# A change to a kernel

A Trainium2 kernel in raw Bass. Each change is traced through the code before it is run; then its result is given, and at the end why.

## The inputs

From the reference program:

~~~python
D_MODEL = 1024
BATCH = 1
SEQ = 1024
DEPTH = 1
MIX_WIDTH = D_MODEL
GLA_WIDTH = MIX_WIDTH // 2
POOL_WIDTH = MIX_WIDTH - GLA_WIDTH
GLA_HEADS = 4
GLA_DV = GLA_WIDTH // GLA_HEADS
GLA_DK = GLA_DV // 2
GLA_KEY_WIDTH = GLA_HEADS * GLA_DK
GLA_GATE_RANK = 16
GLA_TAU = 16.0
GLA_CHUNK = 64
POOL_WINDOWS = (2, 4, 8, 16)
POOL_GROUPS = len(POOL_WINDOWS)
POOL_GROUP_WIDTH = POOL_WIDTH // POOL_GROUPS
PEER_HEADS = 8
PEER_NKEYS = 128
PEER_EXPERTS = PEER_NKEYS * PEER_NKEYS
PEER_QDIM = 256
PEER_HALF = PEER_QDIM // 2
PEER_TOPK = 16
PEER_TOKEN_BLOCK = 128
N_MOD = 6
EPS = 1e-6
IN_SIZES = (GLA_KEY_WIDTH, GLA_KEY_WIDTH, GLA_WIDTH, GLA_WIDTH, GLA_GATE_RANK, GLA_GATE_RANK, POOL_WIDTH)
IN_COLS = sum(IN_SIZES)
IN_SPLITS = tuple(int(s) for s in np.cumsum(IN_SIZES)[:-1])
kernel_name = "hybrid_gla_pool_peer_encoder_layer"
_drawn_inputs = setup_inputs
def setup_inputs(seed: int = 0) -> dict:
    key = jax.random.key(seed)
    ks = jax.random.split(key, 24)
    L, D = DEPTH, D_MODEL
    f32 = jnp.float32
    def nrm(k, shape, scale):
        return jax.random.normal(k, shape, f32) * scale
    def gain(k, shape):
        return 1.0 + 0.01 * jax.random.normal(k, shape, f32)
    return {
        "x": jax.random.normal(ks[0], (BATCH, SEQ, D), f32),
        "c": jax.random.normal(ks[1], (BATCH, D), f32),
        "w_mod": nrm(ks[2], (L, D, N_MOD * D), 0.5 * D ** -0.5),
        "b_mod": nrm(ks[3], (L, N_MOD * D), 0.01),
        "g_pre_mix": gain(ks[4], (L, D)),
        "g_post_mix": gain(ks[5], (L, D)),
        "w_in": nrm(ks[6], (L, D, IN_COLS), D ** -0.5),
        "w_alpha_f": nrm(ks[7], (L, GLA_GATE_RANK, GLA_KEY_WIDTH), GLA_GATE_RANK ** -0.5),
        "b_alpha_f": nrm(ks[8], (L, GLA_KEY_WIDTH), 0.01),
        "w_alpha_b": nrm(ks[9], (L, GLA_GATE_RANK, GLA_KEY_WIDTH), GLA_GATE_RANK ** -0.5),
        "b_alpha_b": nrm(ks[10], (L, GLA_KEY_WIDTH), 0.01),
        "g_gla_head": gain(ks[11], (L, GLA_WIDTH)),
        "w_pool": nrm(ks[12], (L, POOL_GROUPS, POOL_GROUP_WIDTH, POOL_GROUP_WIDTH), POOL_GROUP_WIDTH ** -0.5),
        "pool_scale": gain(ks[13], (L, POOL_WIDTH)),
        "w_out": nrm(ks[14], (L, MIX_WIDTH, D), MIX_WIDTH ** -0.5),
        "g_pre_ffn": gain(ks[15], (L, D)),
        "g_post_ffn": gain(ks[16], (L, D)),
        "w_peer_q": nrm(ks[17], (L, D, PEER_HEADS * PEER_QDIM), D ** -0.5),
        "peer_sub_keys": nrm(ks[18], (L, PEER_HEADS, 2, PEER_NKEYS, PEER_HALF), PEER_HALF ** -0.5),
        "peer_u": nrm(ks[19], (L, PEER_EXPERTS, D), D ** -0.5),
        "peer_v": nrm(ks[20], (L, PEER_EXPERTS, D), PEER_HEADS ** -0.5),
    }
def setup_inputs(seed=0):
    import zlib
    import numpy as np
    out = dict(_drawn_inputs(seed))
    spreads = {}
    factors = {'g_pre_mix': 2.835,
     'g_post_mix': 3.119,
     'b_alpha_f': 7.443,
     'b_alpha_b': 6.528,
     'g_gla_head': 4.303,
     'pool_scale': 3.539,
     'g_post_ffn': 8.0}
    for name, (base, spread) in spreads.items():
        noise = np.random.default_rng([zlib.crc32(name.encode()), seed]).standard_normal(out[name].shape)
        drawn = base * np.exp(spread * noise) if base else spread * noise
        out[name] = jnp.asarray(drawn.astype(out[name].dtype))
    for name, factor in factors.items():
        out[name] = (out[name] * factor).astype(out[name].dtype)
    return out
~~~

## The kernel

This version passes the check below. Parts that the changes do not touch are left out, as marked.

~~~python
from contextlib import ExitStack
import numpy as np
import concourse.bass as bass
from concourse import mybir
F32 = mybir.dt.float32
F32R = mybir.dt.float32r
U32 = mybir.dt.uint32
ALU = mybir.AluOpType
ACT = mybir.ActivationFunctionType
AX = mybir.AxisListType.X
P = 128
D = 1024
S = 1024
KC = D // P
TT = S // P
HALF = 512
N_MOD = 6
EPS = 1e-6
GLA_HEADS, GLA_DK, GLA_DV = 4, 64, 128
# ... lines 20 to 25 left out
PAD = WINDOWS[-1] // 2
# ... lines 27 to 33 left out
GATHERED = 4
LATE = TT - EARLY
DENSE = TT - GATHERED
DTOK = DENSE * P
# ... lines 38 to 40 left out
TURN = 8
# ... lines 42 to 45 left out
TOPK_TILES = TT - HEAD_TILES
HEADS_STAGES = ((0, 1), (2, 3), (4, 5, 6), (7, 8, 9), (10, 11), (12,))
HEADS_LAST = len(HEADS_STAGES)
STEP_STAGES = ((0, 1), (2,), (3,), (4, 5), (6, 7), (8, 9), (10,), (11,), (12,))
PAIR_STEPS = len(STEP_STAGES)
SOFTMAX_AT = PAIRS_OF_HEADS * PAIR_STEPS
TOPK_FROM, TOPK_PERIOD = 7, 40
BATCH = 8
GTOK = 2 * BATCH
GROUP = 8
GATE_BATCHES = P // BATCH
GATE_STEPS = GATE_BATCHES + 1
GATES_FROM, GATES_EVERY = 46, 3
GATES_BEFORE = lambda m: len([s for s in range(DENSE * GATE_STEPS) if s % GATE_STEPS and GATES_FROM + GATES_EVERY * s < m])
EARLY_BATCHES, EARLY_BLOCKS = GATES_BEFORE(N + 2), (GATES_BEFORE(N) + 1) // 2
# ... lines 61 to 67 stand in the diff
LEAD = (1.5, 2.5)
VECS = [("b_mod", N_MOD * KC), ("g_pre_mix", KC), ("g_post_mix", KC), ("b_alpha_f", PAIRS),
        ("b_alpha_b", PAIRS), ("g_gla_head", GLA_HEADS), ("pool_scale", 4), ("g_pre_ffn", KC), ("g_post_ffn", KC)]
VCOL = {}
for _name, _n in VECS:
    VCOL[_name] = (sum(n for _, n in VCOL.values()), _n)
NVEC = sum(n for _, n in VECS)
MOD_TILES = N_MOD * KC
MOD_FIRST = 2 * KC
MOD_AT, MOD_GROUP = (3, 4, 5, 7, 8, 10, 11), 5
QKRP = 12
EXP_AT, SCAN_AT, SCANS_BY = (3, 6), (6, 9), 9
# ... lines 80 to 85 left out
def tile_product(pe, acc, w_hi, w_lo, a_hi, a_lo, halves=(0, 1), chunks=range(KC)):
    for k in chunks:
        wh, wl = w_hi[:, k * P:(k + 1) * P], w_lo[:, k * P:(k + 1) * P]
        for w, a, first, last in ((wh, a_hi, k == 0, False), (wh, a_lo, False, False), (wl, a_hi, False, k == KC - 1)):
            for half in halves:
                cols = slice(half * HALF, (half + 1) * HALF)
                done = pe.matmul(acc[:, cols], w, a[:, k, cols], start=first, stop=last)
# ... lines 93 to 96 left out
def layer(nc, t_in, out):
    g = Layer(nc, t_in, out)
    with ExitStack() as ctx:
        def sem(name):
            return ctx.enter_context(nc.semaphore(name))
        def small(name, shape, dt=F32):
            return ctx.enter_context(nc.sbuf_tensor(name, shape, dt))
        g.sem = sem
        g.x1_d = nc.dram_tensor("x1_d", (TT, P, D), F32, kind="Internal").ap()
# ... lines 106 to 119 left out
        g.gate_rows = small("gate_rows", [P, 2, D])
        g.ssq = small("ssq", [P, 4 * TT])
        g.rstd = small("rstd", [P, 4 * TT])
# ... lines 123 to 133 left out
        with nc.psum_tensor("mix0", [P, D], F32) as mix0, nc.psum_tensor("mix1", [P, D], F32) as mix1:
            g.mps = [mix0, mix1]
            mix_out(g)
            experts(g)
def mod_column(g, dve, col, w):
    return dve.scalar_tensor_tensor(w, w, 1.0, g.silu_row[:], ALU.mult, ALU.mult, accum_out=g.mod[:, bass.ds(col, 1)])
def modulation(g):
    nc, i = g.nc, g.i
    x = g.at("x", 0, [P, TT, D])
    pairs = [g.at(f"w_mod{s}", kb, [P, 2, D]) for s, kb in enumerate((32, 40, 48, 56, 92, 116))]
    w_mod = [pairs[k % len(pairs)] for k in range(KC)]
    hf = [g.at(f"hf{s}", 104 + 4 * s, [P, S]) for s in range(2)]
    junk = g.at("junk_a", 112, [P, D])
# ... lines 147 to 151 left out
    def sem(name):
        g.early_sems.append(g.early.enter_context(nc.semaphore(name)))
        return g.early_sems[-1]
    consts_in, vecs_in, c_in = sem("consts_in"), sem("vecs_in"), sem("c_in")
    x_in = [sem(f"x_in{t}") for t in range(TT)]
# ... lines 157 to 162 left out
    g.w_hi = [g.at(f"w_hi{s}", kb, [P, D], F32R) for s, kb in enumerate((76, 80, 24))]
    g.w_lo = [g.at(f"w_lo{s}", kb, [P, D], F32R) for s, kb in enumerate((84, 88, 28))]
# ... lines 165 to 171 left out
    def sync(sp):
# ... lines 173 to 176 left out
        for t in range(TT):
# ... lines 178 to 191 left out
    def scalar(act):
# ... lines 193 to 195 left out
        for n, tiles in enumerate(XN_GROUPS):
            for t in tiles[1:]:
# ... lines 198 to 200 left out
                act.activation(junk[:], x[:, t, :], ACT.Square, accum_out=g.ssq[:, t:t + 1]).then_inc(ssq_ready, 1)
# ... lines 202 to 205 left out
            cols = slice(tiles[0], tiles[-1] + 1)
            act.activation(g.rstd[:, cols], g.ssq[:, cols], ACT.Sqrt, scale=1.0 / D, bias=g.eps[:]).then_inc(root_ready, 1)
# ... lines 208 to 220 left out
    def vector(dve):
# ... lines 222 to 225 left out
        def finish_columns(k):
            dve.drain()
            dve.tensor_scalar(g.mod[:, k:k + 1], g.mod[:, k:k + 1], g.vec("b_mod")[:, k:k + 1], None, ALU.add)
            dve.tensor_scalar(g.scale1[:, k:k + 1], g.mod[:, KC + k:KC + k + 1], shift_scale[:, k:k + 1],
                              g.vec("g_pre_mix")[:, k:k + 1], ALU.add, ALU.mult).then_inc(cols_ready, 1)
# ... lines 231 to 237 left out
        def square(n):
            t = XN_GROUPS[n][0]
            dve.wait_ge(x_in[t], 16)
            dve.scalar_tensor_tensor(junk_v[n][:], x[:, t, :], 1.0, x[:, t, :], ALU.mult, ALU.mult,
                                     accum_out=g.ssq[:, t:t + 1]).then_inc(squares_ready, 1)
        def normalize(n):
            tiles = XN_GROUPS[n]
            cols = slice(tiles[0], tiles[-1] + 1)
            dve.wait_ge(root_ready, n + 1)
            dve.reciprocal(g.rstd[:, cols], g.rstd[:, cols]).then_inc(rstd_ready, 1)
            dve.wait_ge(rstd_ready, n + 1)
            for t in tiles:
                last = dve.tensor_scalar(x[:, t, :], x[:, t, :], g.rstd[:, t:t + 1], None, ALU.mult)
# ... lines 251 to 258 left out
        dve.tensor_scalar(shift_scale[:], g.vec("b_mod")[:, KC:2 * KC], 1.0, None, ALU.add)
# ... lines 260 to 275 left out
    def tensor(pe):
        starts = {tiles[0]: n for n, tiles in enumerate(XN_GROUPS)}
        def turn(k):
# ... lines 279 to 281 left out
            for t in range(TT):
# ... lines 283 to 301 left out
def projections(g):
    nc, i, sem = g.nc, g.i, g.sem
# ... lines 304 to 307 left out
    g.v = [g.at(f"v{t}", kb, [P, GLA_HEADS * GLA_DV]) for t, kb in enumerate((48, 50, 68, 70, 72, 74, 124, 126))]
# ... lines 309 to 314 left out
        "logits", "logit_out", "exp_ready", "ln_ready", "scan_ready"))
    raw, w_hi, w_lo, raw_in, hi_ready, lo_ready = g.w_raw, g.w_hi, g.w_lo, g.w_raw_in, g.w_hi_ready, g.w_lo_ready
    wv_hi = g.at("wv_hi", 92, [P, KC, HALF], F32R)
    wv_lo = g.at("wv_lo", 108, [P, KC, HALF], F32R)
    w_mod = g.at("w_mod_b", 104, [P, MOD_GROUP, D])
    w_mod_in = sem("w_mod_b_in")
    width = S + 2 * PAD
    win = [g.at(f"win{n}", 76 + 4.125 * n, [P, width]) for n in range(2)]
    pooled = g.at("pooled", 84.25, [P, S])
    w_pool = g.at("w_pool", 88.25, [P, 4, P])
    edges = g.at("edges", 90.25, [P, 4, 2 * PAD])
# ... lines 326 to 332 stand in the diff
    v_done, v_out = sem("v_done"), sem("v_out")
    VP = KC * HALF // D
    mod_group = lambda r: (MOD_FIRST + MOD_GROUP * r, min(MOD_GROUP, MOD_TILES - MOD_FIRST - MOD_GROUP * r))
    acc = g.acc
    lps = g.turn_banks[0]
    with g.banks, nc.Block() as block:
        flat = lambda a: a.rearrange("p a b -> p (a b)")
        z_of = lambda n: za[:] if n == 0 else g.z[:, n - 1, :]
        weights_at = lambda n: 2 if n == 2 else n % 2
        piece = lambda t, n: t[:, 2 * n:2 * n + 2, :].rearrange("p a b -> p (a b)")
        @block.sync
        def _(sp):
# ... lines 345 to 367 left out
            sp.dma_start(flat(g.gate_rows[:]), g.gate_rows_d.to_broadcast([P, 2 * D])).then_inc(rows_in, 16)
            sp.wait_ge(rows_in, 16)
        @block.scalar
        def _(act):
# ... lines 372 to 416 left out
            for t in range(TT):
                if t in POOL_AT:
                    pool_group_out(POOL_AT[t])
                act.wait_ge(v_done, t + 1)
                act.activation(g.v[t][:], acc[1][:, (t % 2) * HALF:(t % 2 + 1) * HALF], ACT.Copy).then_inc(v_out, 1)
        @block.vector
        def _(dve):
# ... lines 424 to 433 left out
            def logit(d, pair):
                bias = g.vec("b_alpha_f" if d == 0 else "b_alpha_b")
                dve.wait_ge(logits, d * PAIRS + pair + 1)
                dve.tensor_scalar(g.prefix[d][:, pair, :], lps[:], bias[:, pair:pair + 1], None, ALU.add).then_inc(logit_out, 1)
            def scan(d):
# ... lines 439 to 444 left out
                for pair in range(PAIRS):
                    row = g.prefix[d][:, pair, :]
                    last = dve.tensor_tensor_scan(row, reset, row, 0.0, ALU.mult, ALU.add)
# ... lines 448 to 462 left out
            rest = slice(MOD_FIRST, MOD_TILES)
            dve.tensor_tensor(g.mod[:, rest], g.mod[:, rest], g.vec("b_mod")[:, rest], ALU.add)
            dve.drain()
            dve.scalar_tensor_tensor(g.scale2[:], g.mod[:, 4 * KC:5 * KC], 1.0, g.vec("g_pre_ffn"), ALU.add, ALU.mult)
            dve.tensor_tensor(g.gate_cols[:, 0:KC], g.mod[:, 2 * KC:3 * KC], g.vec("g_post_mix"), ALU.mult)
            dve.tensor_tensor(g.gate_cols[:, KC:], g.mod[:, 5 * KC:6 * KC], g.vec("g_post_ffn"), ALU.mult)\
               .then_inc(gate_cols_ready, 1)
            def pool_group(n, w):
# ... lines 471 to 474 left out
                while m < w:
# ... lines 476 to 478 left out
                    dve.tensor_tensor(dst[:, lo:hi], src[:, lo - left:hi - left], src[:, lo + right:hi + right], ALU.add)
# ... lines 480 to 484 left out
                dve.scalar_tensor_tensor(pooled[:], body, 1.0 / w, p, ALU.mult, ALU.subtract)
                for e in range(2):
                    cols = slice(0, PAD) if e == 0 else slice(S - PAD, S)
                    dve.tensor_tensor(edge_tmp[:, e * PAD:(e + 1) * PAD], src[:, PAD + cols.start:PAD + cols.stop],
                                      edges[:, n, e * PAD:(e + 1) * PAD], ALU.mult)
                dve.drain()
                for e in range(2):
                    cols = slice(0, PAD) if e == 0 else slice(S - PAD, S)
                    last = dve.tensor_tensor(pooled[:, cols], edge_tmp[:, e * PAD:(e + 1) * PAD], p[:, cols], ALU.subtract)
# ... lines 494 to 503 left out
            for n, w in enumerate(WINDOWS):
                pool_group(n, w)
        @block.tensor
        def _(pe):
            modulate_tensor(pe)
            def pool_product(n):
# ... lines 510 to 514 left out
                for half in range(2):
                    cols = slice(half * HALF, (half + 1) * HALF)
                    last = pe.matmul(acc[0][:, cols], w_pool[:, n, :], pooled[:, cols], start=True, stop=True)
                last.then_inc(pool_mm, 1)
            def logit(d, pair):
# ... lines 520 to 524 left out
                rows = slice(64 * d, 64 * d + RANK)
                for half in range(2):
                    cols = slice(half * HALF, (half + 1) * HALF)
                    last = pe.matmul(lps[:, cols], w_alpha[rows, pair * P:(pair + 1) * P], za[rows, cols], start=True, stop=True)
# ... lines 529 to 538 left out
            for t in range(TT):
                if t >= 2:
                    pe.wait_ge(v_out, t - 1)
                if t in POOL_AT:
                    pool_product(POOL_AT[t])
                dst = acc[1][:, (t % 2) * HALF:(t % 2 + 1) * HALF]
# ... lines 545 to 551 left out
def attention(g):
    nc, i, sem = g.nc, g.i, g.sem
    g.o = g.at("o", 0, [P, TT, GLA_HEADS * GLA_DV])
    prefix = g.prefix
    k_tok = [g.at(f"k_tok{d}", (160, 177)[d], [P, TT, PAIRS * P]) for d in range(2)]
# ... lines 557 to 576 left out
    junk = g.at("junk_o", 176, [P, GLA_DV])
    slots = [g.at(f"wo_raw{s}", kb, [P, D]) for s, kb in enumerate((116, 120, 76, 80, 48, 124))]
# ... lines 579 to 581 left out
    with ExitStack() as banks:
        bank = lambda name: banks.enter_context(nc.psum_tensor(name, [P, 4, P], F32))
# ... lines 584 to 588 left out
        groups = [(d, pair, q) for d in END_ORDER for pair in range(PAIRS) for q in range(TT // 4)]
# ... lines 590 to 599 left out
        def _(pe):
            for n, (d, pair, q) in enumerate(groups):
# ... lines 602 to 604 left out
                for t in range(4):
                    cols = slice((4 * q + t) * P, (4 * q + t + 1) * P)
                    last = pe.transpose(tr[n % 4][:, t, :], g.k_end[d][:, pair, cols], g.ident)
                last.then_inc(kt_ps, 1)
            pe.wait_ge(kt_out, len(groups))
            for n in range(steps):
                if n >= 2:
                    pe.wait_ge(upd_done, n - 1)
                for d in range(2):
                    c = chunk_at(d, n)
                    rows = slice(CHUNK * (c % 2), CHUNK * (c % 2) + CHUNK)
# ... lines 616 to 622 left out
            keys_of = lambda h: slice(GLA_DK * h, GLA_DK * (h + 1))
            def score(m):
                t, pair = m // PAIRS, m % PAIRS
                cols = slice(t * P, (t + 1) * P)
                if m >= 2:
                    pe.wait_ge(sc_out, m - 1)
                for d in range(2):
                    for h in range(2):
                        last = pe.matmul(sps[:, m % 2, h, d, :], g.k_inv[d][keys_of(h), pair, cols],
                                         g.q_dec[d][keys_of(h), pair, cols], start=True, stop=True)
# ... lines 633 to 636 left out
            for m in range(TT * PAIRS):
                t, pair = m // PAIRS, m % PAIRS
                if m + 1 < TT * PAIRS:
# ... lines 640 to 649 left out
                for d in range(2):
                    for half in range(2):
                        c = 2 * t + half
                        rows = slice(CHUNK * half, CHUNK * (half + 1))
# ... lines 654 to 660 left out
        def _(dve):
# ... lines 662 to 664 left out
            def end_keys(d, pair):
                dve.wait_ge(end_exp, END_ORDER.index(d) * PAIRS + pair + 1)
                dve.tensor_tensor(g.k_end[d][:, pair, :], g.z[:, 2 + pair, :], e_end[d][:, pair, :], ALU.mult)\
# ... lines 668 to 684 left out
            for n in range(steps):
                dve.wait_ge(upd_ps, n + 1)
                for d in range(2):
                    c, nxt = chunk_at(d, n), chunk_at(d, n + 1)
                    for pair in range(PAIRS):
                        last = dve.scalar_tensor_tensor(state[:, d, pair, nxt, :], state[:, d, pair, c, :],
                                                        g.gamma[:, d, pair, c:c + 1], upd[d][n % 2][:, pair, :],
                                                        ALU.mult, ALU.add)
                last.then_inc(upd_done, 1)
                dve.drain()
            def invert(t):
                dve.wait_ge(o_root, t + 1)
                cols = slice(t * GLA_HEADS, (t + 1) * GLA_HEADS)
                dve.reciprocal(g.rstd[:, cols], g.rstd[:, cols]).then_inc(o_rstd, 1)
            for m in range(TT * PAIRS):
# ... lines 700 to 708 left out
            invert(TT - 1)
        @block.gpsimd
        def _(pool):
# ... lines 712 to 714 left out
            for d in range(2):
                pool.wait_ge(q_exp, d + 1)
                pool.tensor_tensor(flat(g.q_dec[d]), queries, flat(e_q), ALU.mult).then_inc(queries_done, 1)
                pool.wait_ge(inv_exp, d + 1)
                pool.tensor_tensor(flat(g.k_inv[d]), keys, flat(e_inv[d]), ALU.mult).then_inc(keys_done, 1)
        @block.scalar
        def _(act):
# ... lines 722 to 730 left out
            for n, (d, pair, q) in enumerate(groups):
# ... lines 732 to 743 left out
            for t in range(TT):
                act.wait_ge(o_ps_done, t + 1)
                for head in range(GLA_HEADS):
# ... lines 747 to 749 left out
                    act.activation(junk[:], ops[t % 2][head % 2][:, head // 2, :], ACT.Square,
                                   accum_out=g.ssq[:, n:n + 1]).then_inc(o_ssq, 1)
                act.wait_ge(o_ssq, (t + 1) * GLA_HEADS)
                cols = slice(t * GLA_HEADS, (t + 1) * GLA_HEADS)
                act.activation(g.rstd[:, cols], g.ssq[:, cols], ACT.Sqrt, scale=1.0 / GLA_DV, bias=g.eps[:]).then_inc(o_root, 1)
                act.wait_ge(o_rstd, t + 1)
                for head in range(GLA_HEADS):
                    n = t * GLA_HEADS + head
                    last = act.activation(g.o[:, t, head * GLA_DV:(head + 1) * GLA_DV], ops[t % 2][head % 2][:, head // 2, :],
                                          ACT.Copy, scale=g.rstd[:, n:n + 1])
# ... lines 760 to 762 left out
def mix_out(g):
    nc, i, sem = g.nc, g.i, g.sem
    m_hi, m_lo = g.a_hi, g.a_lo
    mf = [g.at(f"mf{k}", 160 + 4 * k, [P, S]) for k in range(GLA_HEADS)]
    wo_hi = g.at("wo_hi", 52, [P, KC, D], F32R)
    wo_lo = g.at("wo_lo", 84, [P, KC, D], F32R)
    raw, wo_in = g.wo_raw, g.wo_in
    xn = [g.at(f"xn{s}", 4 * s, [P, D]) for s in range(2)]
    xt = [g.at(f"xt{s}", 8 + 4 * s, [P, D]) for s in range(2)]
    junk = g.at("junk_e", 16, [P, D])
    junk_v = g.at("junk_v", 20, [P, D])
    hf = [g.at(f"hf_e{s}", 24 + 4 * s, [P, KC, P]) for s in range(2)]
    retrieval_weights(g)
    xt_in = [sem(f"xt_in{s}") for s in range(2)]
    x1_stored = [sem(f"x1_stored{s}") for s in range(2)]
    wo_hi_ready, wo_lo_ready, ot_ps, mf_ready, m_hi_ready, pooled_lo, heads_lo, mixed = (
# ... lines 779 to 785 stand in the diff
        block = banks.enter_context(nc.Block())
        flat = lambda a: a[:].rearrange("p a b -> p (a b)")
        @block.sync
        def _(sp):
            for n in range(WO_AHEAD, KC):
                if n >= WO_SLOTS:
                    sp.wait_ge(wo_lo_ready, n - WO_SLOTS + 1)
                sp.dma_start(raw[n][:], i["w_out"][:, MIX_ORDER[n], :]).then_inc(wo_in[n], 16)
            sp.wait_ge(ot_ps, GLA_HEADS)
            for t in range(TT):
                if t >= 2:
                    sp.wait_ge(xn_done, t - 1)
                    sp.wait_ge(x1_stored[t % 2], 16 * (t // 2))
                sp.dma_start(xt[t % 2][:], i["x"][t * P:(t + 1) * P, :]).then_inc(xt_in[t % 2], 16)
# ... lines 800 to 803 left out
                if t >= 1:
                    sp.wait_ge(x1_ready, t)
                    sp.dma_start(g.x1_d[t - 1], xt[(t - 1) % 2][:]).then_inc(x1_stored[(t - 1) % 2], 16)
            sp.wait_ge(x1_ready, TT)
            sp.dma_start(g.x1_d[TT - 1], xt[(TT - 1) % 2][:]).then_inc(x1_stored[(TT - 1) % 2], 16)
            for s in range(2):
                sp.wait_ge(x1_stored[s], 16 * TT // 2)
        @block.scalar
        def _(act):
            for n, k in enumerate(MIX_ORDER):
                act.wait_ge(wo_in[n], 16)
                if n >= WO_SLOTS:
                    act.wait_ge(wo_lo_ready, n - WO_AHEAD + 1)
                split_hi(act, wo_hi[:, n, :], raw[n][:]).then_inc(wo_hi_ready, 1)
                if k < GLA_HEADS:
                    act.wait_ge(mf_ready, k + 1)
                split_hi(act, m_hi[:, k, :], mf[k][:] if k < GLA_HEADS else g.z[:, 4 + k, :]).then_inc(m_hi_ready, 1)
            def modulate(t):
                act.wait_ge(xt_ps, t + 1)
                if t >= 2:
                    act.wait_ge(a_ready, t - 1)
                for k in range(KC):
                    last = act.activation(hf[t % 2][:, k, :], otp[t % 2][:, k, :], ACT.Identity,
                                          bias=g.mod[:, 3 * KC + k:3 * KC + k + 1], scale=g.scale2[:, k:k + 1])
# ... lines 828 to 844 stand in the diff
                    split_query(g, act, t - 3)
            modulate(TT - 1)
        @block.vector
        def _(dve):
            def split_wo(n):
                dve.wait_ge(wo_hi_ready, n + 1)
                split_lo(dve, wo_lo[:, n, :], raw[n][:], wo_hi[:, n, :]).then_inc(wo_lo_ready, 1)
            def split_pooled(n):
                k = MIX_ORDER[n]
                dve.wait_ge(m_hi_ready, n + 1)
                split_lo(dve, m_lo[:, k, :], g.z[:, 4 + k, :], m_hi[:, k, :]).then_inc(pooled_lo, 1)
            for k in range(GLA_HEADS):
                split_wo(k)
                split_pooled(k)
                dve.wait_ge(ot_ps, k + 1)
                dve.scalar_tensor_tensor(mf[k][:], flat(otp[k % 2]), g.vec("g_gla_head")[:, k:k + 1], g.z[:, 4 + k, :],
                                         ALU.mult, ALU.mult).then_inc(mf_ready, 1)
            for k in range(GLA_HEADS):
                n = MIX_ORDER.index(k)
                split_wo(n)
                dve.wait_ge(m_hi_ready, n + 1)
                split_lo(dve, m_lo[:, k, :], mf[k][:], m_hi[:, k, :]).then_inc(heads_lo, 1)
            def modulated(t):
# ... lines 868 to 874 stand in the diff
                dve.scalar_tensor_tensor(junk_v[:], mps[t % 2][:], g.rstd[:, 2 * t:2 * t + 1], g.gate_rows[:, 0, :],
                                         ALU.mult, ALU.mult)
# ... lines 877 to 882 stand in the diff
                if t >= 2:
# ... lines 884 to 889 stand in the diff
                    split_query_lo(g, dve, t - 3)
            modulated(TT - 1)
        @block.tensor
        def _(pe):
            def turn_head(h):
                if h >= 2:
                    pe.wait_ge(mf_ready, h - 1)
                for t in range(TT):
                    last = pe.transpose(otp[h % 2][:, t, :], g.o[:, t, h * GLA_DV:(h + 1) * GLA_DV], g.ident)
                last.then_inc(ot_ps, 1)
            def part(t, n, first, final):
                k = MIX_ORDER[n]
                cols = slice(t * P, (t + 1) * P)
                for m, w, start, stop in ((m_hi, wo_hi, first, False), (m_hi, wo_lo, False, False), (m_lo, wo_hi, False, final)):
                    for half in range(2):
                        out = slice(half * HALF, (half + 1) * HALF)
                        last = pe.matmul(mps[t % 2][:, out], m[:, k, cols], w[:, n, out], start=start, stop=stop)
# ... lines 907 to 932 left out
            for t in range(2, TT):
# ... lines 934 to 938 left out
            for n in range(2):
                transpose_xn(TT - 2 + n)
                pe.wait_ge(g.wq_lo_ready, n + 1)
                pe.wait_ge(a_ready, TT // 2)
                pe.wait_ge(x1_ready, TT - 1 + n)
                tile_product(pe, mps[n], g.wq_hi[n], g.wq_lo[n], g.a_hi, g.a_lo, halves=(0,))
# ... lines 945 to 966 left out
def topk_stage(g, dve, stage, scores, tops_out, chosen_out, read_all, done):
# ... lines 968 to 987 left out
    elif stage == 3:
# ... lines 989 to 991 left out
        dve.tensor_tensor(cand[:, 0:n, 0:TOPK], vals[:, 0:n, 0, 0:1].to_broadcast([P, n, TOPK]), vals[:, 0:n, 1, :], ALU.add)
        later = [P, n, TOPK - 1, TOPK // 2]
        dve.tensor_tensor(cand[:, 0:n, TOPK:].rearrange("p c (a b) -> p c a b", b=TOPK // 2),
                          vals[:, 0:n, 0, 1:].unsqueeze(3).to_broadcast(later),
                          vals[:, 0:n, 1, 0:TOPK // 2].unsqueeze(2).to_broadcast(later), ALU.add)
# ... lines 997 to 1010 left out
    elif stage == 8:
        dve.tensor_scalar(hilo[:, 0:n, :, 0], pos[:, 0:n, :], 3, None, ALU.logical_shift_right)
        dve.tensor_scalar(hilo[:, 0:n, :, 1], pos[:, 0:n, :], float(TOPK), 8.0, ALU.is_lt, ALU.mult)
# ... lines 1014 to 1019 left out
    elif stage == 11:
        full = [P, n, TOPK, 2 * (TOPK + 1)]
        each = match.rearrange("p (c k l) i -> p c k (l i)", k=TOPK, l=2)
        dve.tensor_tensor(each, each, idx[:, 0:n].rearrange("p c l i -> p c (l i)").unsqueeze(2).to_broadcast(full), ALU.mult)
    else:
        dve.tensor_reduce(chosen_out, match, AX, ALU.add).then_inc(done, 1)
# ... lines 1026 to 1029 left out
def pair_stage(g, dve, x, pair, stage):
    work = g.s_work[(x * PAIRS_OF_HEADS + pair) % 2]
    scores = [[work[:, c, p, :] for p in range(2)] for c in range(2)]
    heads = slice(2 * pair, 2 * pair + 2)
# ... lines 1034 to 1038 left out
def norm_topk(g, dve, gates, n, turn):
    norm = g.norm[:, 0:n]
    dve.wait_ge(g.exps, turn + 1)
    dve.tensor_reduce(norm, gates, AX, ALU.add)
# ... lines 1043 to 1045 left out
    return dve.tensor_tensor(gates, gates, norm.unsqueeze(2).to_broadcast([P, n, TOPK]), ALU.mult)
def chosen_rows(g, dve, s, chosen):
    dve.scalar_tensor_tensor(g.eidx[:, s, :].rearrange("p (h k) -> p h k", k=TOPK), chosen[:, :, :, 1], float(NKEYS),
                             chosen[:, :, :, 0], ALU.mult, ALU.add)
    dve.drain()
    return dve.tensor_scalar(g.aidx[:, s, :], g.eidx[:, s, :], float((EARLY if s < EARLY else LATE) * P),
                             g.token_col[:, s:s + 1], ALU.mult, ALU.add)
def token_numbers(g, dve):
    dve.scalar_tensor_tensor(g.match[:].rearrange("p a b -> p (a b)")[:, 0:P], g.ident, 1.0, g.iota, ALU.mult, ALU.mult,
                             accum_out=g.token_col[:, 0:1])
    dve.drain()
    for s in range(1, GATHERED):
        dve.tensor_scalar(g.token_col[:, s:s + 1], g.token_col[:, 0:1], float(s % EARLY * P), None, ALU.add)
# ... lines 1059 to 1061 left out
def gate_turn(m):
    step, odd = divmod(m - GATES_FROM, GATES_EVERY)
    if m < GATES_FROM or odd or step >= DENSE * GATE_STEPS:
# ... lines 1065 to 1102 left out
def expert_buffers(g):
    nc, sem = g.nc, g.sem
    g.q = [g.at(f"q{s}", 4 * s, [P, S]) for s in range(2)]
    g.keys = g.at("keys", 8, [P, QTILES, NKEYS])
    g.stage = [g.at(f"stage{s}", 16 + 4 * s, [P, TT, NKEYS]) for s in range(STAGES)]
# ... lines 1108 to 1138 left out
    g.c_hi = [g.at("c_hi0", 50, [P, DTOK], F32R)[:], *(free_hi_r[:, k, HALF:] for k in (0, 1))]
    g.c_lo = [g.at("c_lo0", 36, [P, DTOK], F32R)[:], *(free_hi_r[:, k, HALF:] for k in (2, 3))]
    g.junk = g.at("junk_y", 94, [P, D])
    g.gt = [g.at("gt0", 102, [P, KC, HALF])[:], free_lo[:, :, HALF:]]
    g.x1_dense = [g.at(f"x1_dense{t}", 102 + 4 * t, [P, D]) for t in range(DENSE)]
    g.y = g.rows[0:DENSE]
# ... lines 1145 to 1152 left out
    g.s_in = [sem(f"s_in{s}") for s in range(2)]
    g.shifted, g.exps, g.slots_ready, g.slots_ps = (sem(n) for n in ("shifted", "exps", "slots_ready", "slots_ps"))
    g.compared, g.beats = sem("compared"), sem("beats")
    g.onehot_ready, g.gate_ps, g.gate_high, g.gate_out = (sem(n) for n in (
        "onehot_ready", "gate_ps", "gate_high", "gate_out"))
    g.gate_stored = [sem(f"gate_stored{s}") for s in range(3)]
    g.chosen_ready, g.coef_ready, g.rows_done = (sem(n) for n in ("chosen_ready", "coef_ready", "rows_done"))
    g.picked_in = [sem(f"picked_in{s}") for s in range(PICKS)]
    g.rows_in = [sem(f"rows_in{s}") for s in range(ROWS)]
    g.total_ready, g.total_ssq, g.total_root, g.total_scaled, g.total_out, g.total_stored, g.x1_row_in = (sem(n) for n in (
        "total_ready", "total_ssq", "total_root", "total_scaled", "total_out", "total_stored", "x1_row_in"))
# ... lines 1164 to 1171 stand in the diff
def load_dense_act(g, sp, n):
    sp.dma_start(g.act_in[n % ACTS][:], g.act_late[n][:, (GATHERED - EARLY) * P:]).then_inc(g.act_in_sem[n % ACTS], 16)
def load_gates(g, queue, group, pieces=range(KC)):
    per = DTOK // GTOK // KC
    for k in pieces:
        gates = g.gate_d[k * per:(k + 1) * per, :, group * GROUP:(group + 1) * GROUP, :]
        dst = g.gt[group % 2][:, k, :].rearrange("p (j c) -> p j c", c=GROUP * GTOK)
        queue.dma_start(dst, gates.rearrange("j p n t -> p j (n t)")).then_inc(g.gt_in[group % 2], 16)
def split_expert_hi(g, act, m):
    act.wait_ge(g.raw_in[m % RAWS], 16 * (m // RAWS + 1))
    if m >= SPLITS:
# ... lines 1183 to 1187 left out
def expert_product(g, pe, m, later=0):
# ... lines 1189 to 1193 left out
    acc, w_hi, w_lo = g.mps[m % 2], g.hi[m % SPLITS], g.lo[m % SPLITS]
    if m < N:
        parts = [(acc[:, 0:EARLY * P], slice(0, EARLY * P))]
    else:
        wide = LATE * P // 2
        parts = [(acc[:, half * HALF:half * HALF + wide], slice(EARLY * P + half * wide, EARLY * P + (half + 1) * wide))
                 for half in range(2)]
    for k in range(KC):
        wh, wl = w_hi[:, k * P:(k + 1) * P], w_lo[:, k * P:(k + 1) * P]
        for w, a, first, last in ((wh, g.a_hi, k == 0, False), (wh, g.a_lo, False, False), (wl, g.a_hi, False, k == KC - 1)):
            for dst, cols in parts:
                done = pe.matmul(dst, w, a[:, k, cols], start=first, stop=last)
# ... lines 1206 to 1225 left out
def retrieval_scalar(g, act):
# ... lines 1227 to 1232 left out
    for n in range(QTILES):
        act.wait_ge(g.q_done, n + 1)
        act.activation(g.q[n % 2][:], g.mps[n % 2][:], ACT.Copy).then_inc(g.q_out, 1)
# ... lines 1236 to 1264 left out
def retrieval_tensor(g, pe):
    def product(n, halves=(0, 1)):
        pe.wait_ge(g.wq_lo_ready, n + 1)
        tile_product(pe, g.mps[n % 2], g.wq_hi[n % 2], g.wq_lo[n % 2], g.a_hi, g.a_lo, halves).then_inc(g.q_done, 1)
    def score(n):
# ... lines 1270 to 1272 left out
        for t in range(TT):
# ... lines 1274 to 1284 left out
def sweeps_sync(g, sp):
# ... lines 1286 to 1304 left out
    for m in range(2 * N):
# ... lines 1306 to 1318 left out
        if m == DENSE_FROM:
            sp.wait_ge(g.gate_ps, DENSE * GATE_BATCHES)
# ... lines 1321 to 1332 left out
    for n in range(N):
# ... lines 1334 to 1344 left out
        if group < N // GROUP and part < KC // GATE_PIECES:
            if n == 0:
                sp.wait_ge(g.tile_done, 2 * N)
            elif part == 0:
                sp.wait_ge(g.cf_ready, n)
            load_gates(g, sp, group, range(part * GATE_PIECES, (part + 1) * GATE_PIECES))
        if n == N - GROUP + 1:
            sp.wait_ge(g.cf_ready, N - GROUP)
            for t in range(DENSE):
                sp.dma_start(g.x1_dense[t][:], g.x1_d[GATHERED + t]).then_inc(g.x1_dense_in, 16)
        gathered_steps(m)
# ... lines 1356 to 1369 stand in the diff
        act.activation(gates, gates, ACT.Exp).then_inc(g.exps, 1)
    def gate_evacuation(b):
        act.wait_ge(g.gate_ps, b + 1)
        s = gate_buffer(b)
        if b % 2 == 0:
            act.wait_ge(g.gate_stored[s], 16 * gate_stores(s, b // 2))
        act.activation(g.gate_columns(b), g.gate_psum(0), ACT.Copy).then_inc(g.gate_high, 1)
    def weigh(b, part):
        act.wait_ge(g.compared, b + 1)
        onehot, first = g.onehot_2[onehot_buffer(b)], b % GATE_BATCHES * BATCH
        gate = (g.gate_hi[:].bitcast(F32), g.slots[:, 2, :])[part]
# ... lines 1381 to 1384 left out
    def activate(m):
# ... lines 1386 to 1388 left out
        if m < N:
            act.activation(g.gelu[m % GELUS][:, 0:EARLY * P], g.mps[m % 2][:, 0:EARLY * P], ACT.Gelu).then_inc(g.gelu_done, 1)
        else:
            wide = LATE * P // 2
            act.activation(g.gelu[m % GELUS][:].rearrange("p (a b) -> p a b", b=wide),
                           g.mps[m % 2][:].rearrange("p (a b) -> p a b", b=HALF)[:, :, 0:wide], ACT.Gelu).then_inc(g.gelu_done, 1)
# ... lines 1395 to 1401 left out
    def gathered_root(s):
# ... lines 1403 to 1405 left out
        if s < GATHERED - 1:
            act.activation(g.x1_row, g.total[:].rearrange("p (k c) -> p k c", k=KC), ACT.Square, accum_out=g.ssq[:, s:s + 1])\
               .then_inc(g.total_ssq, 1)
        else:
            act.activation(g.junk[:], g.total[:], ACT.Square, accum_out=g.ssq[:, s:s + 1]).then_inc(g.total_ssq, 1)
        act.wait_ge(g.total_ssq, s + 1)
        act.activation(g.rstd[:, s:s + 1], g.ssq[:, s:s + 1], ACT.Sqrt, scale=1.0 / D, bias=g.eps[:]).then_inc(g.total_root, 1)
# ... lines 1413 to 1433 left out
    for q, t in enumerate(DENSE_ORDER):
        n = GATHERED + t
        act.wait_ge(g.y_summed, q + 1)
        act.activation(g.junk[:], g.yps[t], ACT.Square, accum_out=g.ssq[:, n:n + 1]).then_inc(g.y_ssq, 1)
        act.wait_ge(g.y_ssq, q + 1)
        act.activation(g.rstd[:, n:n + 1], g.ssq[:, n:n + 1], ACT.Sqrt, scale=1.0 / D, bias=g.eps[:]).then_inc(g.y_root, 1)
def sweeps_vector(g, dve):
# ... lines 1441 to 1448 left out
    def compare(b):
# ... lines 1450 to 1454 left out
        for n, rows in enumerate((g.onehot_1[u], g.onehot_2[u][:, :, NKEYS:])):
# ... lines 1456 to 1458 left out
    def add_gate_low(b):
        dve.wait_ge(g.gate_high, b + 1)
        dst = g.gate_columns(b)
        dve.tensor_tensor(dst, dst, g.gate_psum(1), ALU.add).then_inc(g.gate_out, 1)
    def topk_steps(m):
# ... lines 1464 to 1476 left out
        elif at == SOFTMAX_AT + 2:
            last = norm_topk(g, dve, gates, HEADS, x + 1)
            if x < DENSE:
# ... lines 1480 to 1495 left out
    def add_row(e):
        turn, col = divmod(e, TURN)
        cols = slice(turn * TURN, (turn + 1) * TURN)
        if col == 0:
            dve.wait_ge(g.picked_in[turn % PICKS], 16 * TURN * (turn // PICKS + 1))
            gates = g.picked_gates[:].rearrange("p a b -> p (a b)")
            dve.tensor_tensor(g.coef[:, turn % 2, :], g.picked_act[:, cols], gates[:, cols], ALU.mult).then_inc(g.coef_ready, 1)
# ... lines 1503 to 1506 left out
        if e % CHOSEN < 2:
            dve.tensor_scalar(sums, row, coef, None, ALU.mult).then_inc(g.rows_done, 1)
        else:
            dve.wait_ge(g.rows_done, e - 1)
            dve.scalar_tensor_tensor(sums, row, coef, sums, ALU.mult, ALU.add).then_inc(g.rows_done, 1)
    def sum_gathered(s):
# ... lines 1513 to 1515 left out
        dve.tensor_tensor(g.total[:], g.ys[0][:], g.ys[1][:], ALU.add).then_inc(g.total_ready, 1)
    def finish_gathered(s):
        dve.wait_ge(g.total_root, s + 1)
        dve.reciprocal(g.rstd[:, s:s + 1], g.rstd[:, s:s + 1])
        dve.drain()
        dve.scalar_tensor_tensor(g.total[:], g.total[:], g.rstd[:, s:s + 1], g.gate_rows[:, 1, :], ALU.mult, ALU.mult)\
# ... lines 1522 to 1525 left out
        dve.tensor_tensor(total, total, g.x1_row, ALU.add).then_inc(g.total_out, 1)
    def coefficients(n):
# ... lines 1528 to 1534 left out
        dve.tensor_tensor(pieces(g.cf[n % 2]), gates, pieces(g.act_in[n % ACTS]), ALU.mult)\
# ... lines 1536 to 1539 left out
    for m in range(3 * N):
# ... lines 1541 to 1549 left out
            take_slots(x)
        elif x is not None:
            add_gate_low(x * GATE_BATCHES + batch)
        if gate_batch(m + 2) is not None:
            compare(gate_batch(m + 2))
        topk_steps(m)
        for s in range(GATHERED):
            if m == last_row_at(s) + 3:
                finish_gathered(s)
        for e in range(rows_by(m - 1), rows_by(m)):
            add_row(e)
            if e % CHOSEN == CHOSEN - 1:
# ... lines 1562 to 1579 stand in the diff
    index = lambda a, e: a[:, e // CHOSEN, e % CHOSEN:e % CHOSEN + 1]
    def act_complete(last):
        for s in range(GELUS):
            pool.wait_ge(g.act_stored[s], 16 * ((last - s) // GELUS + 1))
    def pick_act(e):
        turn = e // TURN
        if e == EARLY * CHOSEN:
            act_complete(2 * N - 1)
            pool.wait_ge(g.chosen_ready, 2)
        if turn >= PICKS and e % TURN == 0:
            pool.wait_ge(g.picked_in[turn % PICKS], 16 * TURN * (turn // PICKS))
        pool.indirect_dma_start(out=g.picked_act[:, e:e + 1], out_offset=None, in_=act_tables[e // (EARLY * CHOSEN)],
# ... lines 1592 to 1605 left out
        else:
            pool.wait_ge(g.tile_done, tile)
    pool.wait_ge(g.chosen_ready, 1)
    act_complete(N - 1)
    for e in range(GATHERED * CHOSEN):
        for p in range(picks_by(e - 1), picks_by(e)):
            pace(PICKS_FROM + p * ROW_EVERY[0] / 2 if e == 0 else row_issue(e) - ROW_EVERY[e >= rows_by(2 * N - 1)] / 2)
            pick_act(p)
        if e == 0:
            for s in range(2):
                pool.wait_ge(g.gate_stored[s], 16 * gate_stores(s, EARLY_BLOCKS))
# ... lines 1617 to 1626 stand in the diff
        if x:
            pe.wait_ge(g.gate_out, x * GATE_BATCHES)
        else:
            pe.wait_ge(g.s_out, QTILES)
        chosen = g.chosen_a[:, x % 2].rearrange("p h k l -> p (h k) l")
        for n, src in enumerate((chosen[:, :, 0], chosen[:, :, 1], g.gates_a[:, x % 2].rearrange("p h k -> p (h k)"))):
            last = pe.transpose(g.sps_all[:, 0, n, :], src, g.ident)
        last.then_inc(g.slots_ps, 1)
    def gates(b, later=0):
        u = onehot_buffer(b)
        pe.wait_ge(g.onehot_ready, 2 * (b + 1) + 2 * later)
# ... lines 1638 to 1642 left out
    def dense_product(n, later=0):
# ... lines 1644 to 1648 left out
        for q, t in enumerate(DENSE_ORDER):
            if n == 0 and q == 0:
                pe.wait_ge(g.gate_out, DENSE * GATE_BATCHES)
# ... lines 1652 to 1654 left out
            for k, (c, v) in enumerate(((ch, v_hi), (ch, v_lo), (cl, v_hi))):
                for half in range(2):
                    cols = slice(half * HALF, (half + 1) * HALF)
                    done = pe.matmul(g.yps[t][:, cols], c, v[:, cols], start=n == 0 and k == 0, stop=n == N - 1 and k == 2)
            if n == N - 1:
                done.then_inc(g.y_summed, 1)
# ... lines 1661 to 1672 left out
    while m < 2 * N:
        rounds = key_rounds(m)
        if rounds < 2:
            key_steps(m)
            m += 1
            continue
# ... lines 1679 to 1689 left out
def experts(g):
    nc = g.nc
    expert_buffers(g)
    with nc.psum_tensor("sps_all", [P, 2, TT, NKEYS], F32) as sps_all, nc.Block() as block:
        g.sps_all = sps_all
# ... lines 1695 to 1699 left out
        g.yps = [g.mps[0][:], g.mps[1][:], *(sps_all[:, n].rearrange("p t m -> p (t m)") for n in range(2))]
# ... lines 1701 to 1720 left out
def lay_out(a):
    f = np.ascontiguousarray
    one = {k: np.asarray(v)[0] for k, v in a.items() if k not in ("x", "c")}
    cols = lambda v: np.asarray(v).reshape(-1, P).T
# ... lines 1725 to 1740 left out
    return {
        "x": f(np.asarray(a["x"])[0]),
        "vecs": f(np.concatenate([cols(one[n]) for n, _ in VECS], 1)),
# ... lines 1744 to 1769 left out
~~~

## The check

Each version is built for the chip and then run in the instruction-level simulator with its race detector on. The run must end, and the outputs must be finite and agree with the reference within bounds. A version can fail by a data race, a semaphore race, a deadlock, NaN or inf, wrong values, a read of memory that it has not written, or a refusal by the build. The simulator fills memory that was never written with NaN and refuses most reads of bytes that still belong to an earlier tile.

## Change 1, to the kernel above

~~~diff
--- before.py
+++ after.py
@@ -61,7 +61,6 @@
 DENSE_FROM = GATES_FROM + GATES_EVERY * (DENSE * GATE_STEPS - 1) + 3
 DENSE_ORDER = (2, 3, 0, 1)
 GATE_PIECES = 2
-POOL_ADDS = 2
 ROWS_FROM, PICKS, BEATS = 133, 4, 4
 ROW_EVERY = (5 / 12, 7 / 12)
 PICKS_FROM, PICKS_AHEAD = N + 0.75, 12
@@ -326,7 +325,7 @@
     edge_tmp = g.at("edge_tmp", 90.5, [P, 2 * PAD])
     pool_in, silu_done, pooled_ready, pool_mm, pool_out = (sem(n) for n in (
         "pool_in", "silu_r", "pooled_ready", "pool_mm", "pool_out"))
-    POOL_AT = {1: 0, 3: 1, 4: 2, 6: 3}
+    POOL_AT = {2: 0, 4: 1, 5: 2, 7: 3}
     mod_done, gate_cols_ready, rows_stored, rows_in = (sem(n) for n in (
         "mod_b_done", "gate_cols_ready", "rows_stored", "gate_rows_in"))
     tile_done, tile_out = g.tile_done, sem("z_out")
@@ -779,7 +778,7 @@
         sem(n) for n in ("wo_hi_r", "wo_lo_r", "ot_ps", "mf_ready", "m_hi_r", "pooled_lo", "heads_lo", "mixed"))
     mix_root, x1_ready, x1_root, xn_done, xt_ps, hf_ready, a_hi_ready, a_ready = (sem(n) for n in (
         "mix_root", "x1_ready", "x1_root", "xn_done", "xt_ps", "hf_ready", "a_hi_ready", "a_ready"))
-    act_self = sem("act_self_e")
+    mix_ssq, x1_ssq = sem("mix_ssq"), sem("x1_ssq")
     with ExitStack() as banks:
         otp = [banks.enter_context(nc.psum_tensor(f"otp{n}", [P, KC, P], F32)) for n in range(2)]
         mps = g.mps
@@ -828,17 +827,23 @@
                 last.then_inc(hf_ready, 1)
                 act.wait_ge(hf_ready, t + 1)
                 split_hi(act, g.a_hi[:, :, t * P:(t + 1) * P], hf[t % 2][:]).then_inc(a_hi_ready, 1)
-            for t in range(TT):
+            def mix_square(t):
                 act.wait_ge(mixed, t + 1)
-                act.activation(junk[:], mps[t % 2][:], ACT.Square, accum_out=g.ssq[:, 2 * t:2 * t + 1]).then_inc(act_self, 1)
-                act.wait_ge(act_self, 2 * t + 1)
+                act.activation(junk[:], mps[t % 2][:], ACT.Square, accum_out=g.ssq[:, 2 * t:2 * t + 1]).then_inc(mix_ssq, 1)
+                act.wait_ge(mix_ssq, t + 1)
                 act.activation(g.rstd[:, 2 * t:2 * t + 1], g.ssq[:, 2 * t:2 * t + 1], ACT.Sqrt, scale=1.0 / D,
                                bias=g.eps[:]).then_inc(mix_root, 1)
+            def x1_square(t):
                 act.wait_ge(x1_ready, t + 1)
-                act.activation(junk[:], xt[t % 2][:], ACT.Square, accum_out=g.ssq[:, 2 * t + 1:2 * t + 2]).then_inc(act_self, 1)
-                act.wait_ge(act_self, 2 * t + 2)
+                act.activation(junk[:], xt[t % 2][:], ACT.Square, accum_out=g.ssq[:, 2 * t + 1:2 * t + 2]).then_inc(x1_ssq, 1)
+                act.wait_ge(x1_ssq, t + 1)
                 act.activation(g.rstd[:, 2 * t + 1:2 * t + 2], g.ssq[:, 2 * t + 1:2 * t + 2], ACT.Sqrt, scale=1.0 / D,
                                bias=g.eps[:]).then_inc(x1_root, 1)
+            mix_square(0)
+            for t in range(TT):
+                x1_square(t)
+                if t + 1 < TT:
+                    mix_square(t + 1)
                 if t:
                     modulate(t - 1)
                 if t in (3, 4):
@@ -868,7 +873,7 @@
                 dve.wait_ge(a_hi_ready, t + 1)
                 cols = slice(t * P, (t + 1) * P)
                 split_lo(dve, g.a_lo[:, :, cols], hf[t % 2][:], g.a_hi[:, :, cols]).then_inc(a_ready, 1)
-            for t in range(TT):
+            def residual(t):
                 dve.wait_ge(mix_root, t + 1)
                 dve.reciprocal(g.rstd[:, 2 * t:2 * t + 1], g.rstd[:, 2 * t:2 * t + 1])
                 dve.drain()
@@ -877,6 +882,8 @@
                 dve.drain()
                 dve.wait_ge(xt_in[t % 2], 16 * (t // 2 + 1))
                 dve.tensor_tensor(xt[t % 2][:], xt[t % 2][:], junk_v[:], ALU.add).then_inc(x1_ready, 1)
+            residual(0)
+            for t in range(TT):
                 dve.wait_ge(x1_root, t + 1)
                 dve.reciprocal(g.rstd[:, 2 * t + 1:2 * t + 2], g.rstd[:, 2 * t + 1:2 * t + 2])
                 dve.drain()
@@ -884,6 +891,8 @@
                     dve.wait_ge(xt_ps, t - 1)
                 dve.tensor_scalar(xn[t % 2][:], xt[t % 2][:], g.rstd[:, 2 * t + 1:2 * t + 2], None, ALU.mult)\
                    .then_inc(xn_done, 1)
+                if t + 1 < TT:
+                    residual(t + 1)
                 if t:
                     modulated(t - 1)
                 if t in (3, 4):
@@ -1164,8 +1173,8 @@
     g.act_in_sem = [sem(f"act_in_sem{s}") for s in range(ACTS)]
     g.gt_in = [sem(f"gt_in{s}") for s in range(2)]
     g.cf_ready, g.chi_ready, g.clo_ready, g.x1_dense_in = (sem(n) for n in ("cf_r", "chi_r", "clo_r", "x1_dense_in"))
-    g.y_summed, g.y_ssq, g.y_root, g.y_scaled, g.y_added, g.y_out, g.y_stored = (sem(n) for n in (
-        "y_summed", "y_ssq", "y_root", "y_scaled", "y_added", "y_out", "y_stored"))
+    g.y_summed, g.y_ssq, g.y_root, g.y_gated, g.y_out, g.y_stored = (sem(n) for n in (
+        "y_summed", "y_ssq", "y_root", "y_gated", "y_out", "y_stored"))
 def load_raw(g, sp, m):
     src = g.i["u"][m % N] if m < 2 * N else g.i["v"][m - 2 * N]
     sp.dma_start(g.raw[m % RAWS][:], src).then_inc(g.raw_in[m % RAWS], 16)
@@ -1356,14 +1365,13 @@
     for m in range(3 * N, last_row_at(GATHERED - 1) + 5):
         gathered_steps(m)
     for q, t in enumerate(DENSE_ORDER):
-        if q < POOL_ADDS:
-            sp.wait_ge(g.y_added, q + 1)
-        else:
-            sp.wait_ge(g.y_out, q + 1 - POOL_ADDS)
         n = GATHERED + t
-        sp.dma_start(g.out[n * P:(n + 1) * P, :], g.y[t][:]).then_inc(g.y_stored, 16)
+        for half in range(2):
+            cols = slice(half * HALF, (half + 1) * HALF)
+            sp.wait_ge(g.y_out, 2 * q + half + 1)
+            sp.dma_start(g.out[n * P:(n + 1) * P, cols], g.y[t][:, cols]).then_inc(g.y_stored, 16)
     sp.wait_ge(g.total_stored, 16 * GATHERED)
-    sp.wait_ge(g.y_stored, 16 * DENSE)
+    sp.wait_ge(g.y_stored, 2 * 16 * DENSE)
 def sweeps_scalar(g, act):
     def exponents(gates, turn):
         act.wait_ge(g.shifted, turn + 1)
@@ -1562,18 +1570,19 @@
                 sum_gathered(e // CHOSEN)
     if last_row_at(GATHERED - 1) + 3 >= 3 * N:
         finish_gathered(GATHERED - 1)
+    dve.wait_ge(g.x1_dense_in, 16 * DENSE)
     for q, t in enumerate(DENSE_ORDER):
         n = GATHERED + t
+        dve.wait_ge(g.y_summed, q + 1)
+        dve.tensor_tensor(g.y[t][:], g.yps[t], g.gate_rows[:, 1, :], ALU.mult).then_inc(g.y_gated, 1)
         dve.wait_ge(g.y_root, q + 1)
         dve.reciprocal(g.rstd[:, n:n + 1], g.rstd[:, n:n + 1])
         dve.drain()
-        dve.scalar_tensor_tensor(g.y[t][:], g.yps[t], g.rstd[:, n:n + 1], g.gate_rows[:, 1, :], ALU.mult, ALU.mult)\
-           .then_inc(g.y_scaled, 1)
-        if q < POOL_ADDS:
-            continue
-        dve.wait_ge(g.y_scaled, q + 1)
-        dve.wait_ge(g.x1_dense_in, 16 * DENSE)
-        dve.tensor_tensor(g.y[t][:], g.y[t][:], g.x1_dense[t][:], ALU.add).then_inc(g.y_out, 1)
+        dve.wait_ge(g.y_gated, q + 1)
+        for half in range(2):
+            cols = slice(half * HALF, (half + 1) * HALF)
+            dve.scalar_tensor_tensor(g.y[t][:, cols], g.y[t][:, cols], g.rstd[:, n:n + 1], g.x1_dense[t][:, cols],
+                                     ALU.mult, ALU.add).then_inc(g.y_out, 1)
 def sweeps_gpsimd(g, pool):
     v_table = g.i["v"].rearrange("n p d -> (n p) d")
     act_tables = [a.rearrange("n p s -> (n p s)").unsqueeze(1) for a in (g.act_early, g.act_late)]
@@ -1617,10 +1626,6 @@
             pool.wait_ge(g.gate_ps, EARLY_BATCHES)
         pace(row_issue(e))
         fetch_row(e)
-    for q, t in enumerate(DENSE_ORDER[:POOL_ADDS]):
-        pool.wait_ge(g.y_scaled, q + 1)
-        pool.wait_ge(g.x1_dense_in, 16 * DENSE)
-        pool.tensor_tensor(g.y[t][:], g.y[t][:], g.x1_dense[t][:], ALU.add).then_inc(g.y_added, 1)
 def sweeps_tensor(g, pe):
     def transpose_slots(x):
         pe.wait_ge(g.slots_ready, x + 1)
~~~

### Trace

1. The diff in order.
 - `POOL_ADDS` is removed.
 - `POOL_AT` becomes `{2: 0, 4: 1, 5: 2, 7: 3}`. It places pool products (`acc[0]`) between value products (`acc[1]`).
 - `act_self` becomes `mix_ssq` and `x1_ssq`.
 - The ScalarE loop of `mix_out` is split into `mix_square` and `x1_square`, with `mix_square(t + 1)` ahead of `modulate(t - 1)`. It touches `junk`, `mps`, `xt`, `ssq`, `rstd`.
 - The VectorE loop gets `residual(t)`, with `residual(t + 1)` ahead of `modulated(t - 1)`. It touches `junk_v`, `mps`, `xt`, `xn`.
 - `y_scaled` and `y_added` go, and `y_gated` comes.
 - The final stores become halves counted by `y_out`; the last wait is `2 * 16 * DENSE`.
 - The VectorE tail multiplies `g.yps[t]` by `gate_rows` after `y_summed`, then applies `rstd` and adds `x1_dense` in halves.
 - The GpSimd tail adds are removed.

2. `POOL_AT`: can PE and ScalarE wait on each other? PE at t=2 waits `v_out` 1, which ScalarE gives at its t=0. It then issues pool product 0 and value product 2. ScalarE at t=2 takes the pool output, then waits `v_done` 3. Both sides visit the same keys in the same place. At t=4 and t=5 the products are adjacent; ScalarE's pool output 1 comes before its value copy 4, and PE at t=5 only needs `v_out` 4 (copies 0 to 3) plus whatever the left-out product lines wait for. At t=7 PE needs `v_out` 6, copies 0 to 5. The old map had 3 and 4 adjacent in the same way. All four groups stay in order. The inner waits of `pool_product` and `pool_group_out` are left out, but they stay paired by group number, and no printed line ties a group to a particular t.

3. `mix_ssq` and `x1_ssq`: each has one incrementer. For t=0, `mix_ssq` becomes 1 and is waited at 1; `x1_ssq` likewise. For t=7 both reach 8 and are waited at `t + 1` = 8. Each Square on `junk` is complete before the next one is issued, so `junk` is not written by two at once. The semaphore total is +1 here and −1 in `expert_buffers`, so it does not grow at the end.

4. ScalarE order in `mix_out`: mix 0, x1 0, mix 1; x1 1, mix 2, modulate 0; x1 2, mix 3, modulate 1; last x1 7, modulate 6, modulate 7. Can `mix_square(t+1)` wait for something only `modulate(t-1)` frees? It needs `mixed` t+2, so PE must do mix t+1. The final PE loop turns tiles TT−2 and TT−1, so the loop from 2 to 7 plausibly turns t−2 in trip t; its body is left out. On that reading PE trip t+1 turns `xn` t−1, which needs `xn_done` t (printed ahead on VectorE) and `otp[(t-1) % 2]` last read by modulate t−3. ScalarE ran that two trips earlier. For t=3: PE trip 4 turns `xn` 2, which needs modulate 0, issued at ScalarE trip 1. The chain holds.

5. VectorE order: residual 0; xn 0, residual 1; xn 1, residual 2, modulated 0. `residual(2)` waits `mix_root` 3 and `xt_in[0]` 32. The load of tile 2 waits `xn_done` 1 and `x1_stored[0]` 16; the store of tile 0 was issued in SP trip 1 after `x1_ready` 1. All are ahead of residual 2. `residual(7)` comes after xn 6; its load waits `xn_done` 6 and `x1_stored[1]` 48 (tiles 1, 3, 5), and tile 5 is stored in SP trip 6 after `x1_ready` 6. No cycle.
 `modulate(t)` waits `a_ready` t−1, that is modulated t−2. Modulate 5 at ScalarE trip 6 needs modulated 3, at VectorE trip 4. That closes as well.

6. Data in the moved lines: is `xt[t % 2]` overwritten under a reader? Tile t+2 is loaded after `xn_done` t+1, which follows `x1_root`, so the Square and the scaling have both finished. `junk_v` is rewritten by residual t+1 after the addition of residual t, whose `x1_ready` reaches VectorE again through `x1_root`. `rstd` columns 2t and 2t+1 are separate, and each reciprocal follows its root wait. `mps[t % 2]` is read by VectorE only after `mix_root` t+1, so after ScalarE's Square has completed. This place keeps the two readers of one bank apart.

7. Tail buffers: `g.y = g.rows[0:DENSE]`. Their last gathered readers are VectorE's `add_row` instructions. `x1_dense` is now waited once, `16 * DENSE` = 64, before the loop. SP issues those four loads at n == N−7 after `cf_ready` N−8, independent of the tail, so no cycle forms. `y_gated` q+1 orders the product before the in-place half updates, and `dve.drain()` covers the reciprocal before `rstd` is a scalar. The first tensor operation has one PSUM input and one SBUF input, which the Trainium skill's PSUM page allows; the second has SBUF inputs only.

8. Stores: `y_out` goes 1 to 8 on VectorE, and the wait is `2 * q + half + 1`: 1, 2 for q=0; 7, 8 for q=3. Each half writes its own 512 columns of `out`. `y_stored` totals 8·16 = 128 = `2 * 16 * DENSE`. No partial count is waited, so two DMAs on one semaphore do no harm. The removed GpSimd loop takes `y_added` with it, and the printed SP wait for it is gone too.

9. Tail PSUM access: who else reads `g.yps[t]`? ScalarE has `act.wait_ge(g.y_summed, q + 1)` and then `act.activation(g.junk[:], g.yps[t], ACT.Square, ...)`. VectorE now has `dve.wait_ge(g.y_summed, q + 1)` and then `dve.tensor_tensor(g.y[t][:], g.yps[t], g.gate_rows[:, 1, :], ALU.mult)`. Both leave on the same increment. For q=0, t=2: both read `sps_all[:, 0]`, two banks of all 128 partitions, each sweeping 1024 columns from the start.
 Is there any order? The wait on `y_root` stands after the VectorE read. ScalarE waits for `y_summed` and `y_ssq` only, never for `y_gated`. So nothing orders them in either direction. Formerly VectorE read after `y_root`, which followed the Square through `y_ssq`.
 For q=1 (t=3), q=2 (`mps[0]`) and q=3 (`mps[1]`) the same pair stands open.

10. Does a pair of reads matter? The Trainium skill's page on PSUM says that any two of the three engines in one bank and quadrant at once collide, reads against reads included; it reports ScalarE-read with VectorE-read raising the error in every run, with wrong data. The bytes are not changed by either reader, so a detector that only pairs a write with another access would stay silent. The check, however, counts a PSUM bank conflict among data races.

11. Weighing: the mix reordering, the pool placement and the semaphore counts close. The one open place is the simultaneous read of `g.yps[t]` by ScalarE and VectorE, first met at q=0 once `y_summed` reaches 1. It is likely on every schedule where VectorE has finished its earlier work. The remaining doubt is whether the detector counts two readers. The forecast is a PSUM bank conflict, reported as a data race.

Verdict before the run: it fails with a data race (chance of passing: 42 in 100).

### Result

The version failed with a data race.

~~~text
PsumBankConflict: PSUM bank conflict (core 0): DVE READ(sps_all) and the earlier Activation READ(sps_all) both use PSUM bank 4, partitions 0-31, and nothing orders them: the earlier instruction is Activation instruction #2207 and engine DVE is only synchronized with Activation instructions through #2206.
Prior Instruction I-9247 : ACT Activation wait:S[y_summed]>=1 out=[dt.float32@junk_y_3592_set:[[1024, 128], [1, 1024]], dt.float32@ssq_set+6:[[32, 128], [1, 1]]] in=[dt.float32@sps_all_set:[[2048, 128], [1, 1024]], 0, 1, 0] func=ActivationFunctionType.Square  update:S[y_ssq]++1
Current Instruction I-14522 : DVE TensorTensor wait:S[y_summed]>=1 out=[dt.float32@rows2_3552_set:[[1024, 128], [1, 1024]]] in=[dt.float32@sps_all_set:[[2048, 128], [1, 1024]], dt.float32@gate_rows_set+1024:[[2048, 128], [1, 1024]]] op=AluOpType.mult  update:S[y_gated]++1
~~~

## Trying a fix

Step 9 found this fault. Activation #2207 is the q=0 Square (I-9247); I-14522 is VectorE's `g.y_gated` product. Both wait `y_summed` 1 and read `sps_all` bank 4. VectorE must follow the Square, so it should wait `y_ssq` q+1, for all four tiles.

~~~diff
--- before.py
+++ after.py
@@ -1574,5 +1574,5 @@
     for q, t in enumerate(DENSE_ORDER):
         n = GATHERED + t
-        dve.wait_ge(g.y_summed, q + 1)
+        dve.wait_ge(g.y_ssq, q + 1)
         dve.tensor_tensor(g.y[t][:], g.yps[t], g.gate_rows[:, 1, :], ALU.mult).then_inc(g.y_gated, 1)
         dve.wait_ge(g.y_root, q + 1)
~~~

The Square itself increments `y_ssq`, so VectorE reads `yps` only after ScalarE has finished, and the Square's wait on `y_summed` carries the matmul order. The product still precedes the root wait. ScalarE waits for nothing from this VectorE loop, so no cycle forms. Counts stay 1 to 4. The in-place halves and the stores have not been run yet, but they count correctly. A second hidden fault is the small remaining risk. Chance of passing: 93 in 100.

The patched version passed the check.

The pass confirms that waiting for `y_ssq` closes the bank conflict at all four tiles and that the rest of the change satisfies this check; the patched version was not run on a chip. It cures the fault by putting the VectorE read after the Square. The try's "must follow" is stricter than the rule: either order of the two reads would do, and a ScalarE wait for `y_gated` before the Square would also keep them apart. The product can no longer overlap the Square, but it still comes ahead of the `y_root` wait, and the halved additions and stores stay. The printed lines show no second place to mend.

## Why change 1 failed

The deciding rule is in the PSUM page of the Trainium skill: two engines in one bank and quadrant at once collide, reads against reads included. The first kernel was protected by `dve.wait_ge(g.y_root, q + 1)` ahead of its read of `g.yps[t]`, because `y_root` comes from the Sqrt, which waits for the Square's `y_ssq`. The page measured colliding reads on a chip as an error, mostly with wrong data, so the failing version would be exposed to both there whenever its reads overlap.

The trace in hindsight. Step 9 decided it and holds: the `y_root` wait came too late to order the reads. The doubt in steps 10 and 11, whether the checker counts two readers, is settled, since the message pairs two READs.

Steps 2 and 4 rested on left-out lines: the inner waits of the pool product, and the PE loop body, which was read as "plausibly turns t−2". The patched version keeps the new `POOL_AT` and the `mix_out` reordering, so both pass this check; that settles nothing about the chip.

To carry over. When a PSUM read is moved ahead of a wait, check whether another engine may access the same bank and quadrant with nothing ordering the two accesses. Two reads also need an order, and either order will do.
